# A change to a kernel

A Trainium2 kernel in Tile. Each change is traced through the code before it is run; then its result is given, and at the end why.

## The inputs

From the reference program:

~~~python
D_MODEL = 1024
BATCH = 1
SEQ = 1024
DEPTH = 1
MIX_WIDTH = D_MODEL
HG_WIDTH = MIX_WIDTH // 2
HG_HEAD_DIM = 128
HG_HEADS = HG_WIDTH // HG_HEAD_DIM
GL_WIDTH = MIX_WIDTH - HG_WIDTH
GL_HEADS = 4
GL_DV = GL_WIDTH // GL_HEADS
GL_DK = GL_DV // 2
GL_QK = GL_HEADS * GL_DK
GATE_RANK = 16
GATE_TAU = 16.0
CHUNK = 16
N_GROUPS = 8
EXPERTS_PER_GROUP = 8
N_EXPERTS = N_GROUPS * EXPERTS_PER_GROUP
TOP_K = 2
D_EXPERT = D_MODEL // 2
MOE_BLOCK = 128
DEEPNORM_ALPHA = (2.0 * DEPTH) ** 0.25
DEEPNORM_BETA = (8.0 * DEPTH) ** -0.25
LN_EPS = 1e-5
IN_SPLITS = (HG_WIDTH, HG_WIDTH, HG_WIDTH, HG_WIDTH, GL_QK, GL_QK, GL_WIDTH, GATE_RANK, GL_WIDTH)
IN_COLS = sum(IN_SPLITS)
kernel_name = 'hymba_hgrn2_gla_hmoe_deepnorm'
_drawn_inputs = setup_inputs
def setup_inputs(seed: int = 0) -> dict:
    key = jax.random.key(seed)
    ks = jax.random.split(key, 20)
    L = DEPTH
    f32 = jnp.float32
    def nrm(k, shape, scale):
        return jax.random.normal(k, shape, f32) * scale
    col_scale = jnp.concatenate([jnp.full((n,), DEEPNORM_BETA if i in (2, 6) else 1.0, f32)
                                 for i, n in enumerate(IN_SPLITS)])
    return {
        'x': nrm(ks[0], (BATCH, SEQ, D_MODEL), 1.0),
        'w_in': nrm(ks[1], (L, D_MODEL, IN_COLS), D_MODEL ** -0.5) * col_scale,
        'w_a2': nrm(ks[2], (L, GATE_RANK, GL_QK), GATE_RANK ** -0.5),
        'b_a': nrm(ks[3], (L, GL_QK), 0.1),
        'lb_logits': nrm(ks[4], (L + 1, HG_WIDTH), 0.5),
        'norm_h': 1.0 + nrm(ks[5], (L, HG_WIDTH), 0.02),
        'norm_g': 1.0 + nrm(ks[6], (L, GL_WIDTH), 0.02),
        'w_out': nrm(ks[7], (L, MIX_WIDTH, D_MODEL), MIX_WIDTH ** -0.5 * DEEPNORM_BETA),
        'ln1_g': 1.0 + nrm(ks[8], (L, D_MODEL), 0.02),
        'ln1_b': nrm(ks[9], (L, D_MODEL), 0.02),
        'w_group_router': nrm(ks[10], (L, D_MODEL, N_GROUPS), D_MODEL ** -0.5),
        'w_expert_router': nrm(ks[11], (L, D_MODEL, N_EXPERTS), D_MODEL ** -0.5),
        'w_gate': nrm(ks[12], (L, N_EXPERTS, D_MODEL, D_EXPERT), D_MODEL ** -0.5 * DEEPNORM_BETA),
        'w_up': nrm(ks[13], (L, N_EXPERTS, D_MODEL, D_EXPERT), D_MODEL ** -0.5 * DEEPNORM_BETA),
        'w_down': nrm(ks[14], (L, N_EXPERTS, D_EXPERT, D_MODEL), D_EXPERT ** -0.5 * DEEPNORM_BETA),
        'ln2_g': 1.0 + nrm(ks[15], (L, D_MODEL), 0.02),
        'ln2_b': nrm(ks[16], (L, D_MODEL), 0.02),
    }
def setup_inputs(seed=0):
    import zlib
    import numpy as np
    out = dict(_drawn_inputs(seed))
    spreads = {}
    factors = {'w_a2': 2.684,
     'b_a': 6.441,
     'norm_h': 8.0,
     'norm_g': 8.0,
     'ln1_g': 2.947,
     'ln1_b': 2.803,
     'ln2_g': 2.863,
     'ln2_b': 2.858}
    for name, (base, spread) in spreads.items():
        noise = np.random.default_rng([zlib.crc32(name.encode()), seed]).standard_normal(out[name].shape)
        drawn = base * np.exp(spread * noise) if base else spread * noise
        out[name] = __import__('jax').numpy.asarray(drawn.astype(out[name].dtype))
    for name, factor in factors.items():
        out[name] = (out[name] * factor).astype(out[name].dtype)
    return out
~~~

## The kernel

This version passes the check below. Parts that the changes do not touch are left out, as marked.

~~~python
from contextlib import ExitStack
from types import SimpleNamespace
import numpy as np
import concourse.bass as bass
import concourse.tile as tile
from concourse import mybir
from concourse._compat import with_exitstack
F32 = mybir.dt.float32
F32R = mybir.dt.float32r
BF = mybir.dt.bfloat16
I32 = mybir.dt.int32
AF = mybir.ActivationFunctionType
OP = mybir.AluOpType
AX = mybir.AxisListType
PSUM = bass.MemoryType.PSUM
T = 1024
D = 1024
NT = T // 128
KT = D // 128
NH = 8
NE = 64
FF = 512
CAP = 64
GP = 4
NG = NE // (2 * GP)
# ... lines 26 to 49 left out
def mixer_moe_kernel(ctx: ExitStack, tc: tile.TileContext, x_in, xT_in, wf_in, wv_in, wvg_in, wa2_in,
                     cols_in, wout_in, ln_in, wr_in, wg_in, wu_in, wd_in, const_in, out):
    nc = tc.nc
    npair = NE // 2
    V, S, G, PE = nc.vector, nc.scalar, nc.gpsimd, nc.tensor
# ... lines 55 to 59 left out
    ident = cst[:, C_ID:C_ID + 128]
# ... lines 61 to 68 left out
        V.tensor_scalar(ve, var, EPS, None, op0=OP.add)
        y = pool.tile([128, n], F32, name=nm + "y", **pad)
        t = pool.tile([128, n], F32, name=nm + "t", **pad)
        V.tensor_scalar(t.bitcast(I32), ve.bitcast(I32), 1, None, op0=OP.logical_shift_right)
        V.tensor_scalar(y.bitcast(I32), t.bitcast(I32), -1.0, float(0x5F3759DF), op0=OP.mult, op1=OP.add)
        for _ in range(3):
# ... lines 75 to 78 left out
    def after(a, b, reason, kind=mybir.DependencyClass.Sync):
        tc.add_manual_dep(a.ins, b.ins.name, mybir.DependencyInfo(kind, mybir.DependencyReason.DATA), reason=reason)
    def order(a, b, reason):
        after(a, b, reason, mybir.DependencyClass.NoSync)
# ... lines 83 to 97 left out
    small = gl.enter_context(tc.tile_pool(name="small", bufs=2))
# ... lines 99 to 114 left out
    def weights(i, parts=2):
# ... lines 116 to 230 left out
    def first_blocks():
# ... lines 232 to 236 left out
        def ks(i, parts=2):
            return slice(i * KT // parts, (i + 1) * KT // parts)
        def load_x(E, q, i, parts=2):
            E.dma_start(xr[q][:, ks(i, parts)], xT_in[q][:, ks(i, parts)])
# ... lines 241 to 247 left out
        def upper(q, i, parts, copy):
            return copy(xh[:, ks(i, parts), q * 128:q * 128 + 128], xr[q][:, ks(i, parts)])
        def lower(q, i, parts):
            ts = slice(q * 128, q * 128 + 128)
            return V.tensor_tensor(xl[:, ks(i, parts), ts], xr[q][:, ks(i, parts)], xh[:, ks(i, parts), ts], OP.subtract)
# ... lines 253 to 265 left out
        for i in range(2):
            split_w(0, i)
            for q in range(4):
                up = upper(q, i, 2, S.copy if q < 2 else V.tensor_copy)
                if q == 1 and i == 0:
                    early_x = up
            c = split_w(1, i)
            if i == 0:
                order(c, early_x, "x goes first")
        for i in range(2):
            for q in range(4):
                order(lower(q, i, 2), up, "the upper parts go first")
# ... lines 278 to 280 left out
        banks = [[ps_proj.tile([128, 512], F32, name="pp") for _ in range(2)] for _ in range(2)]
        def products(n, w, k, own, cs=slice(0, 512)):
            hi, lo = wts[w]
            ts = slice(n * 512 + cs.start, n * 512 + cs.stop)
            if own:
                PE.matmul(banks[n][w][:, cs], hi[:, k], xh[:, k, ts], start=(k == 0 and cs.start == 0), stop=False)
                PE.matmul(banks[n][w][:, cs], lo[:, k], xh[:, k, ts], start=False, stop=False)
            else:
                PE.matmul(banks[n][w], hi[:, k], xl[:, k, ts], start=False, stop=(k == KT - 1))
                if k == KT - 1:
                    out_ = queue[w][1](banks[n][w], ts)
                    if n == w == 0:
                        order(out_, cast, "x goes first")
        for c0, c1 in ((0, 128), (128, 256), (256, 512)):
            for k in range(KT)[ks(0)]:
                products(0, 0, k, True, slice(c0, c1))
        for own in (True, False):
            for i in range(2):
                for w in range(own and i == 0, 2):
                    for k in range(KT)[ks(i)]:
                        products(0, w, k, own)
        for w in range(2):
            for own in (True, False):
                for k in range(KT):
                    products(1, w, k, own)
        done[0] = 2
        weights(2)
    def setup():
# ... lines 309 to 327 left out
        for t_ in Ab:
            G.memset(t_, 0.0)
        G.memset(ones, 1.0)
# ... lines 331 to 334 left out
    def prepare(u):
# ... lines 336 to 339 left out
        if u < 4:
            V.tensor_scalar(k, k, oml[:, u:u + 1], lb[:, u:u + 1], op0=OP.mult, op1=OP.add)
            S.activation(lg, k, AF.Ln)
            yield
            V.tensor_scalar(k, k, -1.0, 1.0, op0=OP.mult, op1=OP.add)
        else:
# ... lines 346 to 348 left out
            for n in range(4):
# ... lines 350 to 355 left out
                if n % 2:
                    yield
            S.activation(e, e, AF.Exp, scale=-1.0)
            S.activation(e, e, AF.Ln, bias=1.0)
            G.tensor_tensor(lg, lg, e, OP.subtract)
        yield
        for c in range(NT):
            cs = slice(c * 128, (c + 1) * 128)
            V.tensor_tensor_scan(P[:, cs], ones, lg[:, cs], 0.0, OP.mult, OP.add)
            if c % 2:
                yield
    def second(a, li):
        return a.rearrange("p c (n two h) -> p c n two h", two=2, h=1 << li)[:, :, :, 1] if li else a
    def gla(u):
# ... lines 370 to 372 left out
        rows = [slice(hh * dk, (hh + 1) * dk) for hh in range(nh)]
# ... lines 374 to 415 left out
        def scores(li):
            Kt, Qt = kqs.pop(li)
            if li < 5:
                sp = banks([NT, 16 if li else 32])
                for c in range(NT):
                    for hh in range(nh):
                        for j in range(4):
                            o = c * 128 + 32 * j
                            PE.matmul(sp[hh][32 * j:32 * j + 32, c], Kt[rows[hh], o:o + 32],
                                      second(Qt[rows[hh], None, o:o + 32], li)[:, 0], start=True, stop=True)
                masked(sp, li)
                if li == 4:
                    for hh in range(nh):
                        for j in range(4):
                            d_ = slice(32 * j, 32 * j + 32)
                            (G.tensor_copy if hh == 0 else S.copy)(A[hh][d_, :, d_], acc[d_, hh])
            elif li == 5:
                sp = banks([4, 32])
                for c in range(NT):
                    for hh in range(nh):
                        for b in range(2):
                            o = c * 128 + 64 * b
                            u_ = 64 * b + 32 * (c % 2)
                            PE.matmul(sp[hh][u_:u_ + 32, c // 2], Kt[rows[hh], o:o + 32],
                                      Qt[rows[hh], o + 32:o + 64], start=True, stop=True)
# ... lines 441 to 445 left out
            elif nh == 1:
# ... lines 447 to 453 left out
            else:
                sp = banks([NT, 64])
                for c in range(NT):
                    o = c * 128
                    for hh in range(nh):
                        PE.matmul(sp[hh][rows[hh], c], Kt[rows[hh], o:o + 64], Qt[rows[hh], o + 64:o + 128], start=True,
                                  stop=True)
                for hh in range(nh):
                    S.copy(A[hh][0:64, :, 64:128], sp[hh][rows[hh]])
        def decayed_q():
# ... lines 464 to 466 left out
            order(V.tensor_copy(gdec, QI.rearrange("p (c i) -> p c i", i=128)[:, :, 127]), made[6], "scores go first")
            order(V.tensor_tensor(QI, q, QI, OP.mult), made[6], "scores go first")
        def decayed_k():
# ... lines 470 to 474 left out
            if h0 == 0:
                order(decay, heads[-1], "the next weights go first")
            order(V.tensor_tensor(d, k, d, OP.mult), made[4], "scores go first")
        def turn_k(half):
            tp = bank4()
            for i in range(4):
                c = half * 4 + i
                PE.transpose(tp[:, i], dd["k"][:, c * 128:(c + 1) * 128], ident)
            S.copy(dd["KLt"][:, half * 4:half * 4 + 4], tp)
        def states():
            ups = [bank4() for _ in range(2)]
            for c in range(NT - 1):
                up = ups[c // 4][:, c % 4]
                for hh in range(nh):
                    PE.matmul(up[rows[hh]], dd["KLt"][:, c, rows[hh]], VOA[:, c, h0 + hh], start=True, stop=True)
            for c in range(NT - 1):
                up = ups[c // 4][:, c % 4]
                if c == 0:
                    V.tensor_copy(St[:, c], up)
                else:
                    V.scalar_tensor_tensor(St[:, c], St[:, c - 1], dd["gdec"][:, c:c + 1], up, op0=OP.mult, op1=OP.add)
        osb, ssq = [], []
        def outputs(half):
            if not osb:
                osb.extend(g2.tile([128, NT, 128], F32, name="osb") for _ in range(nh))
                ssq.append(small.tile([128, 2, NT], F32, name="ssq")[:, :nh])
            ops = [bank4() for _ in range(nh)]
            for i in range(4):
                c = 4 * half + i
                for hh in range(nh):
                    if c:
                        PE.matmul(ops[hh][:, i], dd["QI"][rows[hh], c * 128:(c + 1) * 128], St[rows[hh], c - 1],
# ... lines 507 to 511 left out
            for hh in range(nh):
                for i in range(4):
                    junk = small.tile([128, 128], BF, name="junk")
# ... lines 515 to 523 left out
        def turn_o(hh):
            gain = cols[:, 10 + h0 + hh:11 + h0 + hh]
            for half in range(2):
                tp = bank4()
                for i in range(4):
                    PE.transpose(tp[:, i], osb[hh][:, half * 4 + i], ident)
# ... lines 530 to 532 left out
    def mixer():
# ... lines 534 to 538 left out
        for _ in prepare(0):
            pass
# ... lines 541 to 544 left out
        for u in range(6):
# ... lines 546 to 593 left out
            next(steps, None)
            fill(38 if u < 5 else 20)
            turns_due()
            next(steps, None)
            un.outputs(0)
            for _ in steps:
                pass
# ... lines 601 to 616 left out
    tb = ctx.enter_context(tc.tile_pool(name="tables", bufs=1, reuse_waits="tile"))
    rank = tb.tile([128, NT, 2], F32, name="rank")
    gatev = tb.tile([128, NT, 2], F32, name="gatev")
    oh12 = tb.tile([128, 2, NT, NE], BF, name="oh12")
    oh1, oh2 = oh12[:, 0], oh12[:, 1]
    msum = tb.tile([128, NE], F32, name="msum")
    trib = tb.tile([128, 128], BF, name="trib")
    oneb = tb.tile([128, 128], BF, name="oneb")
# ... lines 625 to 629 left out
    gidx = tb.tile([128, 2 * NG], I32, name="gidx")
    rtok = tb.tile([128, 2 * NG], F32, name="rtok")
    sidx = tb.tile([128, 2], I32, name="sidx")
    places = tb.tile([128, NE // 2], F32, name="places")
    place = tb.tile([128, 128], BF, name="place")
# ... lines 635 to 638 left out
    tokf = tb.tile([128, NE // 2], F32, name="tokf")
    gcol = tb.tile([128, NE // 2], F32, name="gcol")
    b1 = ExitStack()
    woh, wol = {}, {}
    def load_wout(k, raws, bufs=None):
        for c in range(0, D, 512):
# ... lines 645 to 650 left out
    w2p = ctx.enter_context(tc.tile_pool(name="w2", bufs=W2N, reuse_waits="tile"))
    for k in range(0, KT, 2):
        wt = w2p.tile([128, 2, 2, D], F32R, name="w2u")
        for j in range(2):
            woh[k + j], wol[k + j] = wt[:, j, 0], wt[:, j, 1]
    ohp = b1.enter_context(tc.tile_pool(name="ohp", bufs=2, reuse_waits="tile"))
    def split(t, half):
# ... lines 658 to 661 left out
        G.tensor_tensor(ol, ot, oh, OP.subtract)
        return oh, ol
    with tc.tile_pool(name="wor", bufs=4, reuse_waits="tile") as wor:
# ... lines 665 to 669 left out
    wst.release()
    xpool.release()
    rp = b1.enter_context(tc.tile_pool(name="rp", bufs=2, reuse_waits="tile"))
    sp2 = b1.enter_context(tc.tile_pool(name="sp2", bufs=2, reuse_waits="tile"))
    wr = rp.tile([128, KT, 72], F32, name="wr", bufs=1)
    S.dma_start(wr, wr_in)
    w1p = ctx.enter_context(tc.tile_pool(name="w1", bufs=W1N, side="right", reuse_waits="tile"))
    preR = tc.alloc_tile_pool(name="preR", bufs=1, side="right", reuse_waits="tile")
    rows = preR.tile([128, 4, 2, 512], F32, name="w3u")
    rt = [rows[:, t] for t in range(4)]
# ... lines 680 to 683 left out
    NU = 6 * npair
    utile = {}
    def load_unit(i):
        if i >= NU:
            return None
        src, e = units[i]
        shape = [128, 4, D] if src is wd_in else [128, KT, FF]
        r = i if i < 4 else (i - 2) % (W1N + W2N)
        pool, name = (preR if i == 4 else preL, "w3u") if i in (4, 5) else (w1p, "w1u") if r < W1N else (w2p, "w2u")
        t = pool.tile(shape, F32, name=name)
        sv = src[e].rearrange("(p c) n -> p c n", c=4 if src is wd_in else KT)
        utile[i] = t
        if i < NU - NSPL:
            return nc.sync.dma_start(t, sv)
        if i % 2 == 0:
            pend.append((t, sv))
            return None
        cuts = (0, 2, 3, 4) if i == NU - 1 else (0, 4, 6, KT) if i == NU - 3 else (0, 2, 4) if src is wd_in else (0, 4, KT)
        for a_, b_ in zip(cuts, cuts[1:]):
            for t_, s_ in (pend[-1], (t, sv)):
                d = nc.sync.dma_start(t_[:, a_:b_], s_[:, a_:b_])
        return d
    def load_after(i):
        if i not in (4, 5):
            load_unit(i + W1N + W2N + (2 if i < 4 else 0))
# ... lines 709 to 711 left out
    ps_h = psB.enter_context(tc.tile_pool(name="ps_h", bufs=4, space=PSUM))
    ps_xt = psB.enter_context(tc.tile_pool(name="ps_xt", bufs=2, space=PSUM))
    ps_l = psB.enter_context(tc.tile_pool(name="ps_l", bufs=1, space=PSUM))
    ps_t = psB.enter_context(tc.tile_pool(name="ps_t", bufs=1, space=PSUM))
    tabp = ps_t.tile([128, NE], F32, name="tabp")
    def router(t):
# ... lines 718 to 733 left out
        m = sp2.tile([128, NE], BF, name="m", bufs=3)
        msb = sp2.tile([128, NE], BF, name="msb", bufs=3)
# ... lines 736 to 739 left out
        order(V.tensor_tensor(fin, ei[:, 1:2], ei[:, 0:1], OP.is_gt), mop, "the ranks' product goes first")
# ... lines 741 to 744 left out
        def gates(behind=None):
# ... lines 746 to 753 left out
            ops.append(V.scalar_tensor_tensor(gd, e2, 1.0, gz, op0=OP.add, op1=OP.mult))
            V.reciprocal(gatev[:, t, 0:1], gd)
            V.tensor_tensor(gatev[:, t, 1:2], gatev[:, t, 0:1], e2, OP.mult)
            ops.append(count())
            if behind:
                for o in ops:
                    order(o, behind, "the rows that are to be fetched go first")
# ... lines 761 to 764 left out
    def ranks(t, E=V):
        m, msb, enc = mt.pop(t)
        R = ps_l.tile([128, NE], F32, name="lp")
        PE.matmul(R, oneb, msb, start=True, stop=False)
        PE.matmul(R, trib, m, start=False, stop=True)
# ... lines 770 to 772 left out
        own = t == NT - 1
        if own:
            E.tensor_tensor(rhs[:, :, :, 0], ov, wide(enc), OP.mult)
        ops = []
        for j, oh in enumerate((oh1, oh2)):
            jk = sp2.tile([128, NE], BF, name="jk")
            ops.append(V.scalar_tensor_tensor(jk, oh[:, t], 1.0, R, op0=OP.mult, op1=OP.mult,
                                              accum_out=rank[:, t, j:j + 1]))
        if not own:
# ... lines 782 to 785 left out
        if not own:
# ... lines 787 to 789 left out
    def table_part(k, dst):
        so, rhs = rst[NT - 1]
        for j in range(2):
            for b in range(2):
                PE.matmul(dst[64 * b:64 * b + 64], so[:, j], rhs[:, j, b, k], start=(k == 1 and j == 0), stop=(j == 1))
# ... lines 795 to 803 left out
    def w_out(t, half, ohl, behind=None):
        oh, ol = ohl
        hpt[t] = [ps_h.tile([128, 512], F32, name="hp") for _ in range(2)]
        for n, hp in enumerate(hpt[t]):
            ns = slice(n * 512, (n + 1) * 512)
            for i in range(4):
# ... lines 810 to 814 left out
                if behind and i == 1 - n:
                    order(end, behind, "the router of the tile before goes first")
# ... lines 817 to 820 left out
    def norm1(t):
# ... lines 822 to 826 left out
        first = t % 2 == 0 and t < NT - 2
        if first:
            mvs[t + 1] = sp2.tile([128, 2, 2], F32, name="mv", bufs=2)
        mv2 = mvs[t + 1] if first else mvs.pop(t) if t < NT - 2 else sp2.tile([128, 1, 2], F32, name="mv1", bufs=2)
        V.bn_aggr(mv2[:, 0 if first else mv2.shape[1] - 1], st.rearrange("p a b -> p (a b)"))
        if first:
# ... lines 833 to 837 left out
        V.tensor_scalar(ve, var, EPS, None, op0=OP.add)
        V.tensor_scalar(g.bitcast(I32), ve.bitcast(I32), 1, None, op0=OP.logical_shift_right)
        V.tensor_scalar(hv, var, EPS, -0.5, op0=OP.add, op1=OP.mult)
        V.tensor_scalar(nrs.bitcast(I32), g.bitcast(I32), -1.0, float(0x5F3759DF - 2 ** 31), op0=OP.mult, op1=OP.add)
        for _ in range(3):
            if n == 1:
                newton.append(V.scalar_tensor_tensor(g, nrs, nrs, hv, op0=OP.mult, op1=OP.mult))
# ... lines 845 to 847 left out
            newton.append(V.scalar_tensor_tensor(nrs, g, 1.5, nrs, op0=OP.add, op1=OP.mult))
# ... lines 849 to 852 left out
    def scaled_rows(t):
        r = rt[t]
        rs, nm, _ = stats[t]
# ... lines 856 to 858 left out
    def logits(t):
        r = rt[t]
        tps = []
        for half in range(2):
            tp = ps_xt.tile([128, 4, 128], F32, name="xtp")
            for i in range(4):
                PE.transpose(tp[:, i], r[:, half, i * 128:(i + 1) * 128], ident)
            tps.append(tp)
        lp = (ps_h.tile([128, 512], F32, name="hp") if t > NT - 3 else ps_l.tile([128, 72], F32, name="lp"))[:, :72]
        for half in range(2):
            xt = rp.tile([128, 4, 128], F32, name="xt", bufs=2)
            S.copy(xt, tps[half])
            for i in range(4):
                c = half * 4 + i
                end = PE.matmul(lp, xt[:, i], wrg[:, c], start=(c == 0), stop=(c == KT - 1))
        rs, nm, _ = stats[t]
# ... lines 875 to 877 left out
        else:
            G.tensor_tensor(lg, csb[:, 0], nm.to_broadcast([128, 72]), OP.mult)
            G.tensor_tensor(lg, lg, csb[:, 1], OP.add)
        V.scalar_tensor_tensor(lg, lp, rs, lg, op0=OP.mult, op1=OP.add)
# ... lines 882 to 884 left out
    xa, xb = [rp.tile([128, 4, 128], F32, name="xt", bufs=2).rearrange("p a b -> p (a b)") for _ in range(2)]
# ... lines 886 to 893 left out
    V.tensor_tensor(wrg, wr, lnc[:, 0, :, None].to_broadcast([128, KT, 72]), OP.mult)
# ... lines 895 to 911 left out
    for i in range(2):
        after(load_unit(i), ld, "the first rows of x go before weights that are needed later")
# ... lines 914 to 933 left out
    for t in range(NT):
        last = t == NT - 1
        second = split(t, 1)
        if last:
# ... lines 938 to 940 left out
        w_out(t, 1, second, behind if last else None)
        norm1(t)
        if t > 1:
            if not last:
                ranks(t - 2)
            tables(t - 2)
        if last:
            logits(t)
        elif t:
# ... lines 950 to 959 left out
    xgs, lns, xts = room[:3], room[3:7], room[7]
    rows_of = {(0, 0): xgs[0], (0, 1): xgs[1], (1, 0): xgs[2]}
    ln1, ln2 = lns[:2], lns[2:]
    gates = router(t)
    for i, o in enumerate(ranks(t - 1, G)):
        order(o, newton[-6 + 2 * i], "between the steps of the last tile's norm")
        order(newton[-5 + 2 * i], o, "between the steps of the last tile's norm")
# ... lines 967 to 971 left out
    V.tensor_tensor(tokf, noff, tabp[:, 0:32], OP.add)
    first = V.tensor_scalar(sidx, tokf[:, 0:2], -1.0, None, op0=OP.add)
    gates(first)
# ... lines 975 to 979 left out
    order(V.tensor_copy(gcol, tabp[:, 32:64]), first, "the rows that are to be fetched go first")
    tabs = V.tensor_tensor(gcol, gcol, gt, OP.add)
    own = tb.tile([128, NE // 2], F32, name="own")
    order(V.tensor_tensor(own, noff, tokf, OP.add), tabs, "the tables go first")
    fin = tb.tile([128, NE // 2], BF, name="fin")
    V.tensor_scalar(fin, own, BIG, None, op0=OP.is_lt)
    infront = tb.tile([128, NE // 2], BF, name="infront")
    quads = lambda a_: a_.rearrange("p (g q) -> p g q", q=GP)
    V.memset(infront, 0.0)
    V.tensor_copy(quads(infront)[:, :, 1], quads(fin)[:, :, 0])
    V.tensor_tensor(quads(infront)[:, :, 2], quads(fin)[:, :, 0], quads(fin)[:, :, 1], OP.add)
    V.tensor_copy(rtok.rearrange("p (g c) -> p g c", c=2)[:, :, 1], quads(own)[:, :, GP - 1])
    V.tensor_scalar(gidx.rearrange("p (g c) -> p g c", c=2)[:, :, 1], quads(own)[:, :, GP - 1], -1.0, None, op0=OP.add)
    b1.close()
    psB.close()
    mp = ExitStack()
    ps_g = mp.enter_context(tc.tile_pool(name="ps_g", bufs=2, space=PSUM))
    ps_c = mp.enter_context(tc.tile_pool(name="ps_c", bufs=4, space=PSUM))
    ps_x = mp.enter_context(tc.tile_pool(name="ps_x", bufs=2, space=PSUM))
    m1 = ctx.enter_context(tc.tile_pool(name="m1", bufs=1, reuse_waits="tile"))
    for xg in (xgs[2], xgs[0]):
        G.memset(xg, 0.0)
    mw = ctx.enter_context(tc.tile_pool(name="mw", bufs=2, reuse_waits="tile"))
    preL = tc.alloc_tile_pool(name="preL", bufs=1, reuse_waits="tile")
    load_unit(8)
    def gather(dst, idx):
        return G.indirect_dma_start(out=dst, out_offset=None, in_=x1d,
                             in_offset=bass.IndirectOffsetOnAxis(ap=idx, axis=0),
                             bounds_check=T - 1, oob_is_err=False)
# ... lines 1009 to 1016 stand in the diff
                products(tp[:, i], half * 4 + i)
            for i in range(4):
# ... lines 1019 to 1027 stand in the diff
                PE.matmul(o, part[:, c], m, start=(i == 0), stop=(i == len(ms) - 1))
        return turned(products, halves)
    def product(gp, up):
        sg = mw.tile([128, FF], F32, name="sg", bufs=1)
        S.activation(sg, gp, AF.Silu)
        V.tensor_tensor(sg, sg, up, OP.mult)
        return sg
    def hidden(sg):
        hp = ps_x.tile([128, 4, 128], F32, name="tp")
        sv = sg.rearrange("p (k c) -> p c k", c=4)
        for c in range(4):
            PE.transpose(hp[:, c], sv[:, c], ident)
        hT = mw.tile([128, 4, 128], F32, name="hT", bufs=1)
        V.tensor_copy(hT, hp)
        return hT
    def scaled(yps, n, gate_col, yh, yl):
        ns = slice(n * 512, (n + 1) * 512)
        S.mul(yh[:, ns], yps[n], gate_col)
        return V.scalar_tensor_tensor(yl[:, ns], yps[n], gate_col, yh[:, ns], op0=OP.mult, op1=OP.subtract)
    def norm2(o, stats_of, w, root=None):
        mv = mw.tile([128, 2], F32, name="mv")
        V.bn_aggr(mv, stats_of.rearrange("p a b -> p (a b)"))
        ve, hv, g, rs = [mw.tile([128, 1], F32, name=n_) for n_ in ("zve", "zhv", "zg", "zy")]
        V.tensor_scalar(ve, mv[:, 1:2], EPS, None, op0=OP.add)
        V.tensor_scalar(hv, mv[:, 1:2], EPS, -0.5, op0=OP.add, op1=OP.mult)
        if root:
            S.activation(g, ve, AF.Sqrt)
            for n in range(2):
                ns = slice(n * 512, (n + 1) * 512)
                V.scalar_tensor_tensor(o[:, ns], root[n], mv[:, 0:1], w[0][:, ns], op0=OP.subtract, op1=OP.mult)
            V.reciprocal(rs, g)
        else:
            V.tensor_scalar(g.bitcast(I32), ve.bitcast(I32), 1, None, op0=OP.logical_shift_right)
            V.tensor_scalar(rs.bitcast(I32), g.bitcast(I32), -1.0, float(0x5F3759DF), op0=OP.mult, op1=OP.add)
        for _ in range(1 if root else 3):
            V.scalar_tensor_tensor(g, rs, rs, hv, op0=OP.mult, op1=OP.mult)
            V.scalar_tensor_tensor(rs, g, 1.5, rs, op0=OP.add, op1=OP.mult)
        if not root:
            V.scalar_tensor_tensor(o, o, mv[:, 0:1], w[0], op0=OP.subtract, op1=OP.mult)
        return V.scalar_tensor_tensor(o, o, rs, w[1], op0=OP.mult, op1=OP.add)
    over = m1.tile([128, 1], I32, name="over")
    onum = m1.tile([128, 1], I32, name="onum")
    def count_check():
        n = NE + NG
        msb = mw.tile([128, n], BF, name="omsb", bufs=1)
        V.tensor_copy(msb[:, 0:NE], msum)
        V.tensor_tensor(msb[:, NE:n], quads(infront)[:, :, 2], quads(fin)[:, :, 2], OP.add)
        cnt = ps_x.tile([128, n], F32, name="tp")
        PE.matmul(cnt, oneb, msb, start=True, stop=True)
        f = mw.tile([128, n], F32, name="omax", bufs=1)
        for a_, b_, most in ((0, NE, CAP), (NE, n, 128)):
            V.tensor_scalar(f[:, a_:b_], cnt[:, a_:b_], float(most), None, op0=OP.is_gt)
        V.tensor_reduce(over, f, AX.X, OP.max)
    one1 = m1.tile([128, 1], F32, name="one1")
    def gained(E, o):
# ... lines 1083 to 1090 stand in the diff
        PE.matmul(tp.rearrange("p a b -> p (a b)"), one1.to_broadcast([128, 128]), w.rearrange("p a b -> p (a b)"),
                  start=True, stop=True)
# ... lines 1093 to 1111 stand in the diff
        col = slice(2 * g, 2 * g + 1)
        V.tensor_scalar(rtok[:, col], tp, 0.0, 2 * BIG, op0=OP.is_le, op1=OP.mult)
        V.tensor_tensor(rtok[:, col], rtok[:, col], tp, OP.add)
        V.tensor_scalar(gidx[:, col], rtok[:, col], -1.0, None, op0=OP.add)
    def classes(p):
        return (0, 1) if p % GP < GP - 1 else (1,)
    def fetch_rows(g, cs=(0, 1)):
        for c in cs:
            gather(rows_of[g % 2, c], gidx[:, 2 * g + c:2 * g + c + 1])
    def split_rows(g, c, E):
        x = rows_of[g % 2, c].rearrange("p (k c) -> p c k", c=KT)
        b0, b1, b2 = [parts[:, c, i] for i in range(3)]
        rest = home.tile([128, KT, 128], F32, name="rest", bufs=1)
        S.copy(b0, x)
        o = E.tensor_tensor(rest, x, b0, OP.subtract)
        if g == 0:
            order(o, evacuated, "the sums of the pair before go first")
        S.copy(b1, rest)
        ends[g] = E.tensor_tensor(b2, rest, b1, OP.subtract)
    def pickers(p):
        g, ms = p // GP, []
        for c in classes(p):
            m = mw.tile([128, 128], BF, name="pick", bufs=4)
            V.tensor_scalar(m, trow[0][:, p % GP], rtok[:, 2 * g + c:2 * g + c + 1], None, op0=OP.is_equal)
            ms += [(parts[:, c, i], m) for i in range(3)]
        return ms
    def adders(p):
        m = ring.tile([128, 2, 128], F32R, name="adds", bufs=1)
        V.tensor_scalar(m, grow[0], tokf[:, p:p + 1], None, op0=OP.is_equal)
        return m
    def add_rows(p, m):
        g, q = divmod(p, GP)
        if q == 0:
            sums[g] = [[ps_c.tile([128, 512], F32, name="cp") for _ in range(2)] for _ in range(2)]
        for c in classes(p):
            for n in range(2):
                for i in range(2):
                    PE.matmul(sums[g][c][n], m[:, c], ys[p][:, i, n * 512:(n + 1) * 512], start=(q == 0 and i == 0),
                              stop=(q == GP - 2 + c and i == 1))
        return finish_rows(g, q - GP + 2) if q > GP - 3 else None
    def finish_rows(g, c):
        xg, cps = rows_of[g % 2, c], sums[g][c]
        st = mw.tile([128, 2, 6], F32, name="st")
        if g == NG - 1 and c:
# ... lines 1156 to 1159 left out
            for n in range(2):
                ns = slice(n * 512, (n + 1) * 512)
                V.scalar_tensor_tensor(xg[:, ns], xg[:, ns], ALPHA, cps[n], op0=OP.mult, op1=OP.add)
                V.bn_stats(st[:, n], xg[:, ns])
            norm2(xg, st, ln2)
        outs.append(scatter(out, gidx[:, 2 * g + c:2 * g + c + 1], xg, T))
        return outs[-1]
    ys, outs, sums, ends, trow, grow = {}, [], {}, {}, [], []
    first = gather(xgs[2], sidx[:, 0:1])
    G.memset(one1, 1.0)
    G.memset(xgs[1], 0.0)
    for i in (5, 9):
        after(load_unit(i), first, "the rows of the first pair go before weights that are needed later")
    def spread(j, pool, name):
        tp = pool.tile([128, 4, 128], F32, name=name)
        for k in range(4):
            PE.matmul(tp[:, k], cols[:, 34 + 4 * j + k:35 + 4 * j + k].to_broadcast([128, 128]), ident, start=True,
                      stop=True)
        o = V.tensor_copy(lns[j // 2].rearrange("p (q c) -> p c q", c=8)[:, 4 * (j % 2):4 * (j % 2) + 4], tp)
        order(o, tabs, "the tables go first")
        return o
    def down(p, yps, hT, n, c):
        for b in range(2):
            PE.matmul(yps[n][64 * b:64 * b + 64], hT[:, c, 64 * b:64 * b + 64],
                      utile[6 * p + 4 + b][:, c, n * 512:(n + 1) * 512], start=(c == 0), stop=(c == 3))
    def pairs():
        nonlocal ring, home, parts, evacuated
# ... lines 1187 to 1209 stand in the diff
                add_rows(p - 1, adds)
                own = [mw.tile([128, 128], F32, name="own") for _ in range(2)]
                V.tensor_scalar(own[0], grow[0][:, 1], tokf[:, p:p + 1], None, op0=OP.is_equal)
                V.tensor_scalar(own[1], ident, ALPHA, None, op0=OP.mult)
# ... lines 1214 to 1279 stand in the diff
                for c in range(4):
                    for n in range(2):
                        down(p, yps, hT, n, c)
                if p < last:
                    for n in range(2):
                        scaled(yps, n, gcol[:, p:p + 1], ys[p][:, 0], ys[p][:, 1])
            if q == 0:
                grow[:] = [row_tokens(g)]
                if g + 1 < NG:
                    first_rows(g + 1)
            if p < last:
                adds = adders(p)
            for b in range(2):
                load_after(6 * p + 4 + b)
            if p == npair // 2:
                count_check()
        y = ring.tile([128, 2, D], F32, name="y")[:, 0]
        S.mul(y[:, 0:512], yps[0], gcol[:, last:last + 1])
        V.tensor_scalar(y[:, 512:D], yps[1], gcol[:, last:last + 1], None, op0=OP.mult)
        for n in range(2):
            PE.matmul(sums[NG - 1][1][n], own[0], y[:, n * 512:(n + 1) * 512], start=False, stop=True)
        finish_rows(NG - 1, 1)
    ring = home = parts = evacuated = None
    with tc.manual_schedule(engines={mybir.EngineType.PE}):
        pairs()
    def block_tables():
        bt = w1p.tile([128, 4096], F32, name="w1u")
# ... lines 1307 to 1312 left out
        msb = mw.tile([128, NE + NG], BF, name="omsb", bufs=1)[:, 0:NE]
        V.tensor_copy(msb, msum)
        cnt = ps_x.tile([128, NE], F32, name="tp")
        PE.matmul(cnt, oneb, msb, start=True, stop=True)
        nb, inc, st_ = t1(NE), t1(NE), t1(NE)
        V.tensor_scalar(nb, cnt, 0.0, None, op0=OP.is_gt)
        for k in range(1, 8):
            V.scalar_tensor_tensor(nb, cnt, float(OVB * k), nb, op0=OP.is_gt, op1=OP.add)
        one = t1(NE)
        V.memset(one, 1.0)
        V.tensor_tensor_scan(inc, one, nb, 0.0, OP.mult, OP.add)
# ... lines 1324 to 1327 left out
        for q in range(NOV // 16):
            cm = xts.rearrange("p (a b) -> p a b", b=NE)
# ... lines 1330 to 1334 left out
        V.tensor_scalar(odd, oexp, 1, 1, op0=OP.logical_shift_right, op1=OP.bitwise_and)
# ... lines 1336 to 1338 left out
        for j, oh in enumerate((oh1, oh2)):
            pr = mw.tile([128, NT, NE], F32, name="sg", bufs=1)
# ... lines 1341 to 1345 left out
        V.tensor_scalar(fl, rk, float(OVB), None, op0=OP.is_ge)
# ... lines 1347 to 1349 left out
        for j, oh in enumerate((oh1, oh2)):
            pr = mw.tile([128, NT, NE], F32, name="sg", bufs=1)
# ... lines 1352 to 1373 left out
    def block(i):
        ei = nc.values_load(oexp[0:1, bass.ds(i, 1)], engines=(mybir.EngineType.SP,), min_val=0, max_val=NE - 1,
                            skip_runtime_bounds_check_because="counts of compares with 63 experts' ends")
        oi = mw.tile([128, 2], I32, name="oi", bufs=1)
        oc = mw.tile([128, 1], F32, name="oc", bufs=1)
# ... lines 1379 to 1381 left out
        xo = xgs[0]
        gather(xo, oi[:, 0:1])
        xt = transposed(xo)
        gp = ps_g.tile([128, FF], F32, name="gu")
        up = ps_g.tile([128, FF], F32, name="gu")
        for src, dst in ((wg_in, gp), (wu_in, up)):
            wt = w2p.tile([128, KT, FF], F32, name="w2u")
            nc.sync.dma_start(wt, src[bass.ds(ei, 1)].rearrange("e (p c) n -> p (e c) n", c=KT))
            for c in range(KT):
                PE.matmul(dst, xt[:, c], wt[:, c], start=(c == 0), stop=(c == KT - 1))
        hT = hidden(product(gp, up))
        wt = w2p.tile([128, 4, D], F32, name="w2u")
        nc.sync.dma_start(wt, wd_in[bass.ds(ei, 1)].rearrange("e (p c) n -> p (e c) n", c=4))
        yo = xgs[1]
        for n in range(2):
            ns = slice(n * 512, (n + 1) * 512)
            yp = ps_g.tile([128, FF], F32, name="gu")
            for c in range(4):
                PE.matmul(yp, hT[:, c], wt[:, c, ns], start=(c == 0), stop=(c == 3))
            S.mul(yo[:, ns], yp, oc)
        scatter(yd, oi[:, 1:2], yo, 2 * T)
    def block_sums():
        for t in range(NT):
            z, y0, y1 = xgs[0], xgs[1], xgs[2]
# ... lines 1406 to 1409 left out
            gained(V, z)
            V.tensor_tensor(y0, y0, y1, OP.add)
            V.scalar_tensor_tensor(z, z, ALPHA, y0, op0=OP.mult, op1=OP.add)
            st = mw.tile([128, 2, 6], F32, name="st")
# ... lines 1414 to 1417 left out
            for o in outs:
                after(d, o, "the general path's rows go over the others")
# ... lines 1420 to 1431 left out
def layout(inp):
    f = np.ascontiguousarray
    x = np.asarray(inp["x"])[0]
    w = np.asarray(inp["w_in"])[0].reshape(KT, 128, 3600).transpose(1, 0, 2)
# ... lines 1436 to 1442 left out
    r = {
        "x": f(x),
        "xT": f(x.reshape(NT, 128, KT, 128).transpose(0, 3, 2, 1)),
# ... lines 1446 to 1455 left out
        "wr": f(np.concatenate([np.asarray(inp["w_group_router"])[0], np.asarray(inp["w_expert_router"])[0]], 1)
                .reshape(KT, 128, 72).transpose(1, 0, 2)),
# ... lines 1458 to 1463 left out
def kernel(**inputs):
# ... lines 1465 to 1469 left out
    for name in _INS:
        a = lay[name]
        arrays[f"in_{name}_dram"] = a
        args.append(nc.dram_tensor(f"in_{name}_dram", a.shape, mybir.dt.from_np(a.dtype), kind="ExternalInput").ap())
    args.append(nc.dram_tensor("out_0_dram", (T, D), F32, kind="ExternalOutput").ap())
# ... lines 1475 to 1477 left out
    return np.asarray(r.results[0]["out_0_dram"]).reshape(1, T, D)
~~~

## The check

Each version is built for the chip and then run in the instruction-level simulator with its race detector on. The run must end, and the outputs must be finite and agree with the reference within bounds. A version can fail by a data race, a semaphore race, a deadlock, NaN or inf, wrong values, a read of memory that it has not written, or a refusal by the build. The simulator fills memory that was never written with NaN and refuses most reads of bytes that still belong to an earlier tile. Tile gives a tile its slot at its first write; tiles of one tag take their slots in the order in which the code first writes them, while other ready work may be reordered; a deadlock over slots is found when the kernel is built. The race detector takes semaphore waits and drains, with what follows from them, as order. Queue order serves between TensorE's matmuls and transposes, except in the row-tile case below; on another engine it does not order a compute instruction's write after an earlier compute instruction's read, whatever the distance. It also counts as data races, when nothing orders them, two engines on one PSUM bank and 32-partition quadrant, reads included; two matmuls from different row tiles of one tiling mode into one bank and quadrant; and two Pool instructions in which different Q7 cores both read or both write the same 16 partitions, the cores being counted from each operand's start partition. A wait on an engine's compute instruction covers its earlier compute instructions. Most reads of SBUF or PSUM bytes last written under another tensor's name are refused, padding included.

## Change 1, to the kernel above

~~~diff
--- before.py
+++ after.py
@@ -1009,8 +1009,8 @@
     def scatter(dst, idx, src, rows):
         return G.indirect_dma_start(out=dst, out_offset=bass.IndirectOffsetOnAxis(ap=idx, axis=0),
                              in_=src, in_offset=None, bounds_check=rows - 1, oob_is_err=False)
-    def turned(products, halves):
-        xt = xts.rearrange("p (c s) -> p c s", c=KT)
+    def turned(products, halves, dst=None):
+        xt = (xts if dst is None else dst).rearrange("p (c s) -> p c s", c=KT)
         for half in halves:
             tp = ps_x.tile([128, 4, 128], F32, name="tp")
             for i in range(4):
@@ -1019,9 +1019,9 @@
                 c = half * 4 + i
                 S.activation(xt[:, c], tp[:, i], AF.Identity, bias=cols[:, 42 + c:43 + c], scale=cols[:, 34 + c:35 + c])
         return xt
-    def transposed(src, halves=(0, 1)):
+    def transposed(src, dst=None):
         sv = src.rearrange("p (k c) -> p c k", c=KT)
-        return turned(lambda o, c: PE.transpose(o, sv[:, c], ident), halves)
+        return turned(lambda o, c: PE.transpose(o, sv[:, c], ident), (0, 1), dst)
     def picked(ms, halves):
         def products(o, c):
             for i, (part, m) in enumerate(ms):
@@ -1083,8 +1083,8 @@
         first = E.tensor_tensor(o, o, ln1[0], OP.mult)
         E.tensor_tensor(o, o, ln1[1], OP.add)
         return first
-    def spread_out(col, n, name, pool):
-        w = mw.tile([128, n, 128], F32, name="sg", bufs=1)
+    def spread_out(col, n, name, pool, w=None):
+        w = mw.tile([128, n, 128], F32, name="sg", bufs=1) if w is None else w.rearrange("p (a b) -> p a b", a=n)
         V.tensor_tensor(w, ident[:, None, :].to_broadcast([128, n, 128]), col[:, :, None].to_broadcast([128, n, 128]),
                         OP.mult)
         tp = ps_x.tile([128, n, 128], F32, name="tp")
@@ -1093,19 +1093,24 @@
         wide = pool.tile([128, n, 128], F32, name=name, bufs=1)
         S.copy(wide, tp)
         return wide
-    def slot_tokens(g):
-        return spread_out(tokf[:, GP * g:GP * g + GP], GP, "trow", mw)
-    def row_tokens(g):
-        return spread_out(rtok[:, 2 * g:2 * g + 2], 2, "grow", ring)
+    def slot_tokens(g, w=None):
+        return spread_out(tokf[:, GP * g:GP * g + GP], GP, "trow", mw, w)
+    def row_tokens(g, w=None):
+        return spread_out(rtok[:, 2 * g:2 * g + 2], 2, "grow", ring, w)
     def count_places():
         tp = ps_x.tile([128, NE // 2], F32, name="tp")
         PE.matmul(tp, oneb, infront, start=True, stop=False)
         PE.matmul(tp, trib, fin, start=False, stop=True)
         V.scalar_tensor_tensor(places, tp, 1.0, fin, op0=OP.add, op1=OP.mult)
     def first_rows(g):
+        for _ in first_rows_of(g):
+            pass
+    def first_rows_of(g):
         tp = ps_x.tile([128, 1], F32, name="tp")
         for q in range(GP - 1):
             col = slice(GP * g + q, GP * g + q + 1)
+            if q == 2:
+                yield
             m = mw.tile([128, 128], F32, name="own")
             V.tensor_scalar(m, place, places[:, col], None, op0=OP.is_equal)
             PE.matmul(tp, m, tokf[:, col], start=(q == 0), stop=(q == GP - 2))
@@ -1187,23 +1192,91 @@
         last = npair - 1
         for j, (pool, name) in enumerate([(ps_g, "gu")] * 2 + [(ps_c, "cp")] * 4):
             spread(j, pool, name)
+        def rows_by(p, u, dst, xt, between={}):
+            for c in range(KT):
+                for b in range(2):
+                    PE.matmul(dst[64 * b:64 * b + 64], xt[:, c, 64 * b:64 * b + 64], utile[6 * p + u + b][:, c],
+                              start=(c == 0), stop=(c == KT - 1))
+                if c in between:
+                    between[c]()
+            for b in range(2):
+                load_after(6 * p + u + b)
+        def gate(p, gp):
+            sg = mw.tile([128, FF], F32, name="sg", bufs=1)
+            return sg, S.activation(sg, gp, AF.Silu)
+        def all_scaled(p, yps):
+            ys[p] = ring.tile([128, 2, D], F32R, name="y")
+            return [scaled(yps, n, gcol[:, p:p + 1], ys[p][:, 0], ys[p][:, 1]) for n in range(2)][-1]
+        def next_rows(g):
+            for c in range(2):
+                order(gained(G, rows_of[g % 2, c]), ends[g], "the next group's rows go first")
+            if g + 1 < NG:
+                fetch_rows(g + 1)
         xt = transposed(xgs[2])
-        for p in range(npair):
+        gather(xgs[0], sidx[:, 1:2])
+        fetch_rows(0, (1,))
+        gp = ps_g.tile([128, FF], F32, name="gu")
+        rows_by(0, 0, gp, xt)
+        sg, _ = gate(0, gp)
+        xt1 = transposed(xgs[0], xgs[2])
+        up = ps_g.tile([128, FF], F32, name="gu")
+        firsts = first_rows_of(0)
+        rows_by(0, 2, up, xt, {2: count_places, 4: lambda: next(firsts), 6: lambda: next(firsts, None)})
+        fetch_rows(0, (0,))
+        V.tensor_tensor(sg, sg, up, OP.mult)
+        gp = ps_g.tile([128, FF], F32, name="gu")
+        hT = []
+        def first_hidden():
+            hT.append(hidden(sg))
+            trow[:] = [slot_tokens(0, xts[:, 0:512])]
+        rows_by(1, 0, gp, xt1, {4: first_hidden})
+        hT = hT[0]
+        sg, _ = gate(1, gp)
+        yps = [ps_c.tile([128, 512], F32, name="cp") for _ in range(2)]
+        for n in range(2):
+            for c in range(4):
+                down(0, yps, hT, n, c)
+        preL.release()
+        preR.release()
+        home = ctx.enter_context(tc.tile_pool(name="home", bufs=1, side="right", reuse_waits="tile"))
+        parts = home.tile([128, 2, 3, KT, 128], BF, name="parts")
+        ring = ctx.enter_context(tc.tile_pool(name="ring", bufs=1, reuse_waits="tile"))
+        rows_of[1, 1] = ring.tile([128, D], F32, name="rows")
+        G.memset(rows_of[1, 1], 0.0)
+        evacuated = all_scaled(0, yps)
+        for c in (1, 0):
+            split_rows(0, c, V)
+        up = ps_g.tile([128, FF], F32, name="gu")
+        rows_by(1, 2, up, xt1, {4: lambda: grow.append(row_tokens(0, xts[:, 512:768]))})
+        V.tensor_tensor(sg, sg, up, OP.mult)
+        for j in (6, 7):
+            spread(j, ps_c, "cp")
+        hT = hidden(sg)
+        next_rows(0)
+        first_rows(1)
+        adds = adders(0)
+        picks = pickers(2)
+        yps = [ps_g.tile([128, 512], F32, name="gu") for _ in range(2)]
+        ys[1] = ring.tile([128, 2, D], F32R, name="y")
+        for n in range(2):
+            for c in range(4):
+                down(1, yps, hT, n, c)
+            if n == 0:
+                add_rows(0, adds)
+                picked(picks, (0,))
+            scaled(yps, n, gcol[:, 1:2], ys[1][:, 0], ys[1][:, 1])
+        xt = picked(picks, (1,))
+        adds = adders(1)
+        for p in range(2):
+            for u in range(4, 6):
+                load_after(6 * p + u)
+        for p in range(2, npair):
             g, q = divmod(p, GP)
-            if p == 0:
-                gather(xgs[0], sidx[:, 1:2])
-                fetch_rows(0, (1,))
-            if p == 1:
-                for c in (1, 0):
-                    split_rows(0, c, V)
             if q == 1:
-                for c in range(2):
-                    order(gained(G, rows_of[g % 2, c]), ends[g], "the next group's rows go first")
-                if g + 1 < NG:
-                    fetch_rows(g + 1)
+                next_rows(g)
             if q > 1 and g + 1 < NG:
                 split_rows(g + 1, q - 2, G)
-            if 0 < p < last:
+            if p < last:
                 picks = pickers(p + 1)
             if p == last:
                 gp = ps_x.tile([128, FF], F32, name="tp")
@@ -1214,66 +1287,32 @@
             else:
                 gp = ps_g.tile([128, FF], F32, name="gu")
             up = ps_g.tile([128, FF], F32, name="gu")
-            for u, dst in ((0, gp), (2, up)):
-                for c in range(KT):
-                    if p == last and u == 2 and c == 0:
-                        for n in range(2):
-                            PE.matmul(sums[g][1][n], own[1], rows_of[g % 2, 1][:, n * 512:(n + 1) * 512], start=False,
-                                      stop=False)
-                    for b in range(2):
-                        PE.matmul(dst[64 * b:64 * b + 64], xt[:, c, 64 * b:64 * b + 64], utile[6 * p + u + b][:, c],
-                                  start=(c == 0), stop=(c == KT - 1))
-                for b in range(2):
-                    load_after(6 * p + u + b)
-                if u == p == 0:
-                    count_places()
-                    first_rows(0)
-                if u == 0:
-                    sg = mw.tile([128, FF], F32, name="sg", bufs=1)
-                    silu = S.activation(sg, gp, AF.Silu)
-                    if p == last:
-                        order(S.activation(mw.tile([128, 1], F32, name="zve"), one1, AF.Sqrt), silu, "one table, then the other")
-                    elif p:
-                        add_rows(p - 1, adds)
-                    if p == last - 1:
-                        order(G.drain(), outs[-1], "the rows that are complete go first")
+            rows_by(p, 0, gp, xt)
+            sg, silu = gate(p, gp)
+            if p == last:
+                order(S.activation(mw.tile([128, 1], F32, name="zve"), one1, AF.Sqrt), silu, "one table, then the other")
+                for n in range(2):
+                    PE.matmul(sums[g][1][n], own[1], rows_of[g % 2, 1][:, n * 512:(n + 1) * 512], start=False, stop=False)
+            else:
+                add_rows(p - 1, adds)
+            if p == last - 1:
+                order(G.drain(), outs[-1], "the rows that are complete go first")
+            rows_by(p, 2, up, xt)
             V.tensor_tensor(sg, sg, up, OP.mult)
-            if p == 0:
-                spread(6, ps_c, "cp")
-                spread(7, ps_c, "cp")
-            if p == 0:
-                transposed(xgs[0], (0,))
-            elif p < last:
+            if p < last:
                 picked(picks, (0,))
             hT = hidden(sg)
-            yps = [ps_g.tile([128, 512], F32, name="gu") if p else ps_c.tile([128, 512], F32, name="cp") for _ in range(2)]
-            if 0 < p < last:
+            yps = [ps_g.tile([128, 512], F32, name="gu") for _ in range(2)]
+            if p < last:
                 ys[p] = ring.tile([128, 2, D], F32R, name="y")
             for n in range(2) if p < last - 1 else ():
                 for c in range(4):
                     down(p, yps, hT, n, c)
                 if n == 0:
-                    if p == 0:
-                        xt = transposed(xgs[0], (1,))
-                        fetch_rows(0, (0,))
-                        trow[:] = [slot_tokens(0)]
-                    else:
-                        xt = picked(picks, (1,))
+                    xt = picked(picks, (1,))
                     if q == 2 and g + 1 < NG:
                         trow[:] = [slot_tokens(g + 1)]
-                if p:
-                    scaled(yps, n, gcol[:, p:p + 1], ys[p][:, 0], ys[p][:, 1])
-            if p == 0:
-                preL.release()
-                preR.release()
-                home = ctx.enter_context(tc.tile_pool(name="home", bufs=1, side="right", reuse_waits="tile"))
-                parts = home.tile([128, 2, 3, KT, 128], BF, name="parts")
-                ring = ctx.enter_context(tc.tile_pool(name="ring", bufs=1, reuse_waits="tile"))
-                rows_of[1, 1] = ring.tile([128, D], F32, name="rows")
-                G.memset(rows_of[1, 1], 0.0)
-                ys[p] = ring.tile([128, 2, D], F32R, name="y")
-                for n in range(2):
-                    evacuated = scaled(yps, n, gcol[:, p:p + 1], ys[p][:, 0], ys[p][:, 1])
+                scaled(yps, n, gcol[:, p:p + 1], ys[p][:, 0], ys[p][:, 1])
             if p > last - 2:
                 if p < last:
                     xt = picked(picks, (1,))
~~~

### Trace

1. The diff, in order.
   - `turned` and `transposed` gain `dst`; `halves` leaves `transposed`. Buffers: `xts`, or a caller's row tile.
   - `spread_out`, `slot_tokens` and `row_tokens` gain `w`, which replaces the `sg`-tag scratch tile.
   - `first_rows` becomes a wrapper over the generator `first_rows_of`, which yields before q = 2. It touches `places`, tag `own`, a `ps_x` bank, `rtok` and `gidx`.
   - `pairs` gains `rows_by`, `gate`, `all_scaled` and `next_rows`.
   - Pairs 0 and 1 are unrolled, with `xt1` in `xgs[2]` and scratch in `xts`. The loop runs from 2 to 31 without the p = 0 and p = 1 branches.

2. `xt1 = transposed(xgs[0], xgs[2])`. Does overwriting `xgs[2]` destroy something still needed? Its only earlier content is pair 0's rows, which `xt = transposed(xgs[2])` reads before that. The shape [128, 1024] splits as KT = 8 by 128, as `xts` does. Tile orders the S writes after the PE reads. The next owner is `rows_of[(1, 0)]`, whose gather comes after the `rows_by(1, 2, up, xt1, ...)` reads. Closed for the data of pairs 0 and 1.

3. Scratch in `xts`. `slot_tokens(0, xts[:, 0:512])` runs at c = 4 of `rows_by(1, 0, gp, xt1, ...)`. The last reader of `xts` as pair 0's operand is `rows_by(0, 2, up, xt, ...)`, already issued. 512 = 4 × 128 and 768 − 512 = 2 × 128, so both rearranges fit. The next write of `xts` is `picked(picks, (0,))`, after both spreads. Closed.

4. Python cells. `first_hidden` reads `sg` when called, at c = 4, before `sg, _ = gate(1, gp)` rebinds it. `hT` is the list at that call; `hT = hT[0]` comes later. `grow.append` fills an empty list before `adders(0)`. Closed.

5. `sg` has bufs=1. Pair 0's tile is last read by the transposes of `hidden(sg)` inside `rows_by(1, 0)`; pair 1's Silu writes the next tile after that on PE's written order. The old `slot_tokens` would have needed the same slot; the new `w` avoids it. No slot cycle.

6. PSUM slots under PE's manual order.
   - `gu`, two slots: spreads 0 and 1, gp0, up0, gp1, up1, two of yps1. gp1 needs gp0's Silu, up1 needs `V.tensor_tensor(sg, sg, up, OP.mult)` of pair 0, and yps1 needs Silu 1 and the second product. All depend on PE work written earlier.
   - `cp`, four slots: spreads 2 to 5, two of yps0, spreads 6 and 7, then four sums in `add_rows(0, adds)`. yps0 is freed by `all_scaled(0, yps)`, and the spreads by V copies.
   - `tp`, two slots: the generator's tile is live from c = 4 to its readers after c = 6. The tile beside it is the one of `count_places`, read by V. `hidden` follows later.
   
   The interleaved accumulations go to different tiles, and two live PSUM tiles never share a bank. Closed.

7. Weight loads. Calls come as 0, 1, 2, 3, 6, 7, 8, 9, then 4, 5, 10, 11, where the old order had 4, 5 before 6. `if i not in (4, 5)` makes 4 and 5 do nothing, so the loading sequence is unchanged. Reads by `down(1, ...)` come before loads on behalf of 10 and 11. `preL` and `preR` are released after `down(0, ...)`, the last reader of units 4 and 5. Closed.

8. Group 0's row indices. `fetch_rows(0, (1,))` reads `gidx[:, 1]`, written for all odd columns by `V.tensor_scalar(gidx.rearrange("p (g c) -> p g c", c=2)[:, :, 1], ...)`. `fetch_rows(0, (0,))` reads `gidx[:, 0]`. Its writer is the end of `first_rows_of(0)`, finished by `next(firsts, None)` at c = 6 of `rows_by(0, 2)`. The fetch stands after it. Closed.

9. Group 1's row indices. The new lines are `hT = hidden(sg)`, `next_rows(0)`, `first_rows(1)`, in that order. `next_rows(0)` ends in `if g + 1 < NG: fetch_rows(g + 1)`, that is `fetch_rows(1)`, with c = 0 and c = 1. It gathers with `gidx[:, 2:3]` and `gidx[:, 3:4]`. Column 3 is odd and written. Who writes column 2 before this?
   - The printed writer of even columns is `V.tensor_scalar(gidx[:, col], rtok[:, col], -1.0, ...)` with `col = slice(2 * g, 2 * g + 1)`. For g = 1 that runs in `first_rows(1)`, the next line.
   - The earlier `first_rows_of(0)` writes column 0 only.
   - In the old loop, p = 0 ended with `if g + 1 < NG: first_rows(g + 1)`, and p = 1 called `fetch_rows(1)`. The unrolled code has swapped the two.

10. Could scheduling restore the order? Tile takes dependencies from the order in which the code issues accesses. The gather's read of column 2 precedes the write, so the edge is write-after-read and the write waits for the gather. No order() edge says otherwise. On every schedule, column 2 is read before `first_rows(1)` writes it.

11. What does the gather find? No printed line fills `gidx` as a whole; lines 625 to 629 and 975 to 979 are left out, so an unseen fill cannot be excluded. Without one, the bytes were never written, or carry an earlier tensor's name, since `tables` is opened after the mixer's pools. The check counts either as a failing read. With a fill or garbage above `T - 1`, skipped by `oob_is_err=False`, group 1's class-0 rows would be missing and `xgs[2]` would keep `xt1`: finite but wrong output.

12. Remaining places. In the loop, `first_rows(2)` runs at the end of p = 4 and `next_rows(1)` at p = 5, so later groups keep the right order. `pickers(3)` at p = 2 stands before `slot_tokens(1)`. `adders(1)` follows `add_rows(0, adds)`. At p = last, the residual products still lie between the first `add_rows(p - 1, adds)`, printed in context, and `finish_rows(NG - 1, 1)`. `split_rows(0, c, V)` follows `evacuated`. Nothing else surfaces.

13. Weighing. The single fault is certain on every schedule: the index read of `gidx[:, 2:3]` in `next_rows(0)` ahead of `first_rows(1)`. The forecast is a read of bytes not yet written, met at that gather. Wrong values are the lesser alternative, should the read itself pass.

Verdict before the run: it reads memory that it has not written, or goes out of bounds (chance of passing: 4 in 100).

### Result

The version read memory that it had not written, or went out of bounds.

~~~text
RuntimeError: Attempt to read data for sbuf tensor gidx_4796 (id: 373) accessed memory that's potentially conflicting with
  - gahl_101 (line 102, id: 15)
~~~

## Trying a fix

Step 9 found it. The message's `gidx_4796` (id: 373) is the gather's index operand; its column 2 still holds bytes of `gahl_101` (line 102, id: 15), the stale-name case of step 11. The repair must issue `first_rows(1)` before `next_rows(0)`; the loop keeps that order already.

~~~diff
--- before.py
+++ after.py
@@ -1253,6 +1253,6 @@
             spread(j, ps_c, "cp")
         hT = hidden(sg)
+        first_rows(1)
         next_rows(0)
-        first_rows(1)
         adds = adders(0)
         picks = pickers(2)
~~~

`first_rows(1)` now writes column 2 of `gidx` before `fetch_rows(1)` reads it, so Tile makes the gather wait for that write. Its `ps_x` tile still follows `hidden(sg)`, and the TensorE order is unchanged, so no slot cycle is added. The gather into `xgs[2]` still comes after the last reads of `xt1`. What remains is a fault in the unrolled pairs that the early stop hid, such as a race. Chance of passing: 87 in 100.

The patched version passed the check.

The pass confirms that exchanging the two calls is enough under the check; it does not show which column the refused read met, and the patched version was not run on a chip. The try gives column 2 as the message's fact: the message names `gidx` but no column, and column 2 follows from the code. The patch cures the fault with the one order the data needs and gives up no part of the change.

## Why change 1 failed

The rule comes from the check: most reads of bytes last written under another tensor's name are refused, and this gather's index read is one of them. An index column must therefore be written, in the order of the code, before the gather that reads it.

The replaced loop protected these lines: p = 0 ended with `first_rows(g + 1)`, and the fetch came only at p = 1.

A chip would be harmed too: the gather would take leftover bits as row numbers. Group 1's class-0 rows would be wrong, or skipped under `oob_is_err=False`, and are not gathered again (not run).

The trace in hindsight. Steps 9 and 10 decided it and hold: the index read stands one call before its only printed writer, and no scheduling restores the order.

Step 11 left open an unseen fill of `gidx` in left-out lines; the message settles that some of the bytes read still carried another tensor's name. Its branch of finite but wrong rows is therefore not the first failure in this run. The recount of banks, columns and load calls, and step 12's order for later groups, are supported by the pass of the patched version; no second fault showed.

To carry over. When calls are moved, as in unrolling a loop's first trips by hand, check for each read, a gather's read of its index column included, that the call writing those bytes still precedes it, above all where two helper calls for the same next group have changed places.
